# A change to a kernel

A Trainium2 kernel in raw Bass. Each change is traced through the code before it is run; then its result is given, and at the end why.

## The inputs

From the reference program:

~~~python
D_MODEL = 1024
BATCH = 1
SEQ = 512
DEPTH = 2
N_META = 16
CHUNK = 128
EPS = 1e-6
SSD_HEADS = 16
SSD_HEAD_DIM = 64
SSD_INNER = SSD_HEADS * SSD_HEAD_DIM
SSD_GROUPS = 4
SSD_STATE = 128
SSD_CONV = 4
SSD_XBC = SSD_INNER + 2 * SSD_GROUPS * SSD_STATE
RET_HEADS = 4
RET_QK_DIM = 256
RET_V_DIM = 256
RET_QK_WIDTH = RET_HEADS * RET_QK_DIM
RET_WIDTH = RET_HEADS * RET_V_DIM
SB_HEADS = 16
SB_HEAD_DIM = 64
SB_WIDTH = SB_HEADS * SB_HEAD_DIM
LRU_WIDTH = 1024
LRU_BLOCKS = 8
LRU_BLOCK = LRU_WIDTH // LRU_BLOCKS
LRU_CONV = 4
LRU_C = 8.0
FFN_DIM = 2816
FFN_CONV = 3
MIX0_IN = SSD_INNER + SSD_XBC + SSD_HEADS + 2 * RET_QK_WIDTH + 2 * RET_WIDTH
MIX0_OUT = SSD_INNER + RET_WIDTH
MIX1_IN = 3 * SB_WIDTH + 2 * LRU_WIDTH
MIX1_OUT = SB_WIDTH + LRU_WIDTH
kernel_name = 'hybrid_ssd_retention_stickbreak_rglru_block'
~~~

The reference program's inputs, by name, type and shape:

~~~text
x: float32 [1, 512, 1024]
meta_tokens: float32 [16, 1024]
l0_mix_norm: float32 [1024]
l0_w_in: float32 [1024, 7184]
l0_ssd_conv_w: float32 [4, 2048]
l0_ssd_conv_b: float32 [2048]
l0_ssd_dt_bias: float32 [16]
l0_ssd_a_log: float32 [16]
l0_ssd_d: float32 [16]
l0_ssd_norm: float32 [1024]
l0_ret_norm: float32 [1024]
l0_w_out: float32 [2048, 1024]
l0_ffn_norm: float32 [1024]
l0_ffn_w_in: float32 [1024, 5632]
l0_ffn_conv_w: float32 [3, 5632]
l0_ffn_conv_b: float32 [5632]
l0_ffn_w_out: float32 [2816, 1024]
l1_mix_norm: float32 [1024]
l1_w_in: float32 [1024, 5120]
l1_lru_conv_w: float32 [4, 1024]
l1_lru_conv_b: float32 [1024]
l1_lru_wa: float32 [8, 128, 128]
l1_lru_ba: float32 [1024]
l1_lru_wx: float32 [8, 128, 128]
l1_lru_bx: float32 [1024]
l1_lru_lambda: float32 [1024]
l1_w_out: float32 [2048, 1024]
l1_ffn_norm: float32 [1024]
l1_ffn_w_in: float32 [1024, 5632]
l1_ffn_conv_w: float32 [3, 5632]
l1_ffn_conv_b: float32 [5632]
l1_ffn_w_out: float32 [2816, 1024]
final_norm: float32 [1024]
~~~

## The kernel

This version passes the check below. Parts that the changes do not touch are left out, as marked.

~~~python
import concourse.bass as bass
from concourse import mybir
from contextlib import ExitStack
P = 128
D_MODEL, SEQ, N_META = 1024, 512, 16
T = SEQ + N_META
H2 = T // 2
FROM_MIX1, FROM_CONV1, FROM_OUT = 12, 14, N_META
KD = D_MODEL // P
EPS = 1e-6
SSD_HEADS, SSD_GROUPS, HEAD = 16, 4, 64
HPG = SSD_HEADS // SSD_GROUPS
RET_HEADS = 4
SB_SCALE = HEAD ** -0.5
# ... lines 15 to 19 left out
NT = 5
# ... lines 21 to 23 left out
CAUSAL = sum(WJ)
# ... lines 25 to 27 left out
BANKS = [(0, 512, 0), (1, 416, 512), (2, 416, 928)]
RET_PIECES = [(0, 0, 288, 0, 0, 0), (0, 288, 240, 1, 0, 288), (1, 128, 400, 2, 0, 528),
              (2, 256, 272, 1, 240, 928), (3, 384, 144, 0, 288, 1200), (4, 512, 16, 0, 432, 1344)]
SSD_OUT = (((0, 256, 0), (256, 272, 3)), ((0, 256, 1), (256, 272, 2)))
# ... lines 32 to 55 stand in the diff
                  ("ssd_cw", 64), ("ssd_cb", 16), ("ssd_norm", 8), ("ret_norm", 8),
                  ("f0_cw", 3 * 2 * KF), ("f0_cb", 2 * KF), ("f1_cw", 3 * 2 * KF), ("f1_cb", 2 * KF),
                  ("lru_cw", 32), ("lru_cb", 8), ("lru_ba", 8), ("lru_bx", 8), ("lru_lam", 8),
                  ("ssd_d", 16), ("ssd_dtb", 1), ("ssd_alog", 1)]:
# ... lines 60 to 67 left out
DT_ROWS, DT_GROUPS, DT_AT = 32, 4, 264
TQ = T // DT_GROUPS
EARLY = (tuple(range(8)), (0, 1, 2, 3, 8, 9, 10, 11))
LATE = tuple(tuple(k for k in range(16) if k not in e) for e in EARLY)
H_TILES = (slice(0, 1), slice(1, 2), slice(2, 4), slice(4, 6), slice(6, 8))
H_FIRST = {t.start: c for c, t in enumerate(H_TILES)}
ZEROS_AHEAD = 22
LAST_HALVES = (slice(N_META, N_META + 256), slice(N_META + 256, T))
OUT_RUNS = ((slice(0, 2), slice(2, 4), slice(4, 6), slice(6, 8)),
            (slice(0, 2), slice(2, 4), slice(4, 6), slice(6, 7), slice(7, 8)))
PIECE_BREAK = {0: 256, FROM_MIX1: 272}
# ... lines 79 to 88 left out
class Chain:
    def __init__(self, eng, sem):
        self.eng, self.sem, self.base, self.n = eng, sem, 0, 0
    def link(self, ins):
        ins.then_inc(self.sem, 1)
        self.n += 1
        self.eng.wait_ge(self.sem, self.base + self.n)
# ... lines 96 to 101 left out
def build(nc, x_h, vec_h, cst_h, dec_h, w_dt, w_ssd, w_ret, w_out0, w_fi0, w_fo0, w_l1, w_out1, w_fi1, w_fo1,
# ... lines 103 to 106 left out
    with ctx:
        def sb(name, shape, dt=f32, where=ctx):
            return where.enter_context(nc.sbuf_tensor(name, shape, dt))
# ... lines 110 to 121 left out
        late_eye = sb("late_eye", [P, P])
        ident, ones = cst[:, 0:P], cst[:, P:2 * P]
# ... lines 124 to 133 left out
        with scope() as mix:
            yT = sb("yT", [P, 16, T], f32, mix)
# ... lines 136 to 169 left out
                rq_lo = sb("rq_lo", [P, 2, T], f32r, s2)
                v_hi, v_lo = (sb(n, [P, LONG, 256], f32r, s2) for n in ("v_hi", "v_lo"))
                sdec_hi, sdec_lo = (sb(n, [P, OFF[LONG]], f32r, s2) for n in ("sdec_hi", "sdec_lo"))
# ... lines 173 to 179 stand in the diff
                sv_tok = [sb(f"sv_tok{s}", [P, NT, P], f32, s3) for s in range(2)]
                lbuf = sb("lbuf", [P, CAUSAL], f32, s3)
                reach = sb("reach", [P, CAUSAL], f32, s3)
                wts = [sb(f"wts{s}", [P, WTS], f32, s3) for s in range(2)]
                lt, lb = (sb(n, [P, T], f32, s3) for n in ("lt", "lb"))
# ... lines 185 to 196 left out
        sp_ = ctx.enter_context(nc.psum_tensor("small", [P, 4, 512], f32))
# ... lines 198 to 201 left out
        def pieces_of(t0):
            if T - t0 == 512:
                return [(0, t0, 512, 0)]
            at = PIECE_BREAK[t0]
            return [(0, t0, at - t0, 512 - (at - t0)), (1, at, T - at, 0)]
        def gout(s, t0=0):
            return flat(gp[s][:])[:, pieces_of(t0)[0][3]:pieces_of(t0)[0][3] + T - t0]
        sp_flat = flat(sp_[:])
        def pcol(name, c=0, n=1, rows=P):
            return vec[0:rows, bass.ds(COLS[name] + c, n)]
        cs_d = nc.dram_tensor("cs_scratch", [SSD_HEADS, T], f32, kind="Internal").ap()
# ... lines 213 to 220 left out
        v_seq, a_seq = sem("v_seq"), sem("a_seq")
# ... lines 222 to 249 left out
        z_done, l_done, reach_done, keys_done, wb_done, w_done, pv_done = (
            sem(n) for n in ("z_done", "l_done", "reach_done", "keys_done", "wb_done", "w_done", "pv_done"))
        lm_done, tvs_done, svmain_done, svtok_done, ysb_done, gu_done, gth_done, ylru_done = (
            sem(n) for n in ("lm_done", "tvs_done", "svmain_done", "svtok_done", "ysb_done", "gu_done", "gth_done", "ylru_done"))
        turned_in = sem("turned_in")
        prep_done, spl_done, spl_ln, zero_done = sem("prep_done"), sem("spl_done"), sem("spl_ln"), sem("zero_done")
        def send(eng, h, run):
            tiles, toks = OUT_RUNS[h][run], LAST_HALVES[h]
            eng.wait_ge(final_done, h * len(OUT_RUNS[0]) + run + 1)
            eng.dma_start(out[:, tiles, toks.start - N_META:toks.stop - N_META], yT[:, tiles, toks]).then_inc(out_done, 16)
        block = ctx.enter_context(nc.Block())
        @block.sync
        def _(sp):
            def unit(w, src, kt=KD):
                wait_count(sp, lo_done, w.v - 1)
                sp.dma_start(raw[w.par][:, 0:kt * P], src).then_inc(raw_in[w.par], 16)
            for c, tiles in enumerate(H_TILES):
                sp.dma_start(hT[:, tiles, :], x_h[:, tiles, :]).then_inc(h_in[c], 16)
# ... lines 268 to 280 left out
            def stream(base, n, src, kt=KD):
                with sp.Fori(0, n // 2) as i:
                    for s in range(2):
                        unit(At(2, i, base + s), src[2 * i + s], kt)
# ... lines 285 to 287 left out
            def turn_heads(i, b):
                if isinstance(i, int) and i == 0:
                    sp.wait_ge(zero_done, 1)
                for c, src, dst in ((0, qs[b % 2], q_turned), (1, ks[b % 2], k_turned)):
                    if isinstance(i, int):
                        t = At(10, i, T_L1 + 5 * b + c)
# ... lines 294 to 300 stand in the diff
                        if c == 4:
                            if isinstance(i, int):
                                sp.wait_ge(unit_done, W_L1)
# ... lines 304 to 330 left out
        def _(pe):
            def gemm(w, t, rhs_hi, rhs_lo, k0=0, kt=KD, first=True, last=True, ready=None, after=None, t0=0,
                     freed=None, psum=None, width=P):
                psum = gp[t.par] if psum is None else psum
                pe.wait_ge(lo_done, w.v + 1)
                if first:
                    wait_count(pe, pair_free[t.par], t.half)
                for k in range(kt):
                    if ready is not None:
                        pe.wait_ge(ready[0], ready[1] + k0 + k + 1)
                    cols = slice(k * P, k * P + width)
                    for n, (wp, rp) in enumerate(((whi, rhs_hi), (whi, rhs_lo), (wlo, rhs_hi))):
                        for h, q0, n_cols, c0 in pieces_of(t0):
                            ins = pe.matmul(psum[:, h, c0:c0 + n_cols], wp[w.par][:, cols], rp[:, k0 + k, q0:q0 + n_cols],
                                            start=first and k == 0 and n == 0,
# ... lines 346 to 348 left out
                    elif freed is not None:
                        ins.then_inc(freed, 1)
                    if after is not None:
# ... lines 352 to 361 left out
            def to_tokens(src, bank0, done):
                for i in range(NT):
                    for c in range(2):
                        ins = pe.transpose(sp_[0:SZ[i], bank0 + i // 2, (i % 2) * 256 + c * P:(i % 2) * 256 + (c + 1) * P],
                                           src[:, c, P * i:P * i + SZ[i]], ident)
                ins.then_inc(done, 1)
            def causal(keys, queries, done):
                for j, q0, n, b, c0, _ in PIECES:
                    ins = pe.matmul(sp_[0:SZ[j], b, c0:c0 + n], keys[:, P * j:P * j + SZ[j]], queries[:, q0:q0 + n],
                                    start=True, stop=True)
                ins.then_inc(done, 1)
            def ret_scores(r):
                pe.wait_ge(rlo_done, 2 * (r + 1))
                for j, q0, n, b, c0, _ in RET_PIECES:
                    for d in range(2):
                        for p, (kk, qq) in enumerate(((rk_hi, rq_hi), (rk_hi, rq_lo), (rk_lo, rq_hi))):
                            ins = pe.matmul(sp_[0:SZ[j], b, c0:c0 + n], kk[:, d, P * j:P * j + SZ[j]],
                                            qq[:, d, q0:q0 + n], start=d == 0 and p == 0, stop=d == 1 and p == 2)
                ins.then_inc(sc_done, 1)
            def zeros_ahead(n):
                pe.wait_ge(zeros_done, 1)
                for _ in range(n):
                    pe.matmul(sp_[:, 0, 0:448], eyes[:, 0:P], eyes[:], start=True, stop=True)
            def dt_products():
                pe.wait_ge(dtw_done, 1)
                for k in range(KD):
                    for g in range(DT_GROUPS):
                        ins = pe.matmul(sp_[DT_ROWS * g:DT_ROWS * (g + 1), 1, DT_AT:DT_AT + TQ], dtw[:, k, :],
                                        hT[:, k, TQ * g:TQ * (g + 1)], start=k == 0, stop=k == KD - 1,
                                        skip_group_check=True)
# ... lines 392 to 396 left out
            def dt_turned(k):
                if k == 2:
                    pe.wait_ge(cs_done, 1)
                    pe.wait_ge(third_done, 1)
                    for n, src in enumerate((dtx, csr)):
                        for i in range(NT):
                            ins = pe.transpose(sp_[0:SZ[i], 2, 80 * n + 16 * i:80 * n + 16 * i + 16],
                                               src[:, P * i:P * i + SZ[i]], ident[0:16, 0:16])
# ... lines 405 to 423 left out
            def ssd_values(g, c):
                pe.wait_ge(m_done, HPG * g + 2 * c + 2)
                for j in range(NT):
                    for q0, n, b in SSD_OUT[c]:
                        at, skip = max(q0, P * j), max(P * j - q0, 0)
                        if skip >= n:
                            continue
                        for e in range(2):
                            rows = slice(HEAD * e, HEAD * (e + 1))
                            ins = pe.matmul(sp_[rows, b, skip:n], x_dt[0:SZ[j], j, P * c + HEAD * e:P * c + HEAD * (e + 1)],
                                            dec[2 * c + e][0:SZ[j], OFF[j] + at - P * j:OFF[j] + q0 + n - P * j],
                                            start=j == 0, stop=P * (j + 1) >= min(q0 + n, T), skip_group_check=True)
# ... lines 436 to 451 left out
            def ret_values(c):
                for j in range(NT):
                    for q0, n, b in MIXED[c]:
                        at, skip = max(q0, P * j), max(P * j - q0, 0)
                        if skip >= n:
                            continue
                        cols, ch_ = slice(OFF[j] + at - P * j, OFF[j] + q0 + n - P * j), slice(c * P, (c + 1) * P)
# ... lines 459 to 461 left out
                        for p, (vv, ss) in enumerate(passes):
                            ins = pe.matmul(sp_[:, b, skip:n], vv[0:SZ[j], j, ch_], ss[0:SZ[j], cols],
                                            start=j == 0 and p == 0,
                                            stop=p == len(passes) - 1 and P * (j + 1) >= min(q0 + n, T),
                                            skip_group_check=True)
# ... lines 467 to 501 left out
            def project(wb, tb, rhs_hi, rhs_lo, kt, ready, per=2, t0=0, whole=True):
                def tile(i, s, first_pair):
                    for kh in range(per):
                        gemm(At(2 * per, i, wb + per * s + kh), At(2, i, tb + s), rhs_hi, rhs_lo, k0=kh * kt, kt=kt,
                             first=kh == 0, last=kh == per - 1, ready=ready if first_pair and s == 0 else None,
# ... lines 507 to 517 left out
                          after=norm_behind(n) if s == 0 else None, t0=t0)
                with pe.Fori(1, KF) as i:
                    for s in range(2):
                        hgemm(At(2, i, wb + s), At(2, i, tb + s), t0=t0)
# ... lines 522 to 539 stand in the diff
                ins.then_inc(z_done, 1)
            def to_keys(n, e):
                head = 2 * n + e
# ... lines 543 to 562 stand in the diff
            def values_first(n, b):
# ... lines 564 to 570 stand in the diff
                    q0 = max(N_META, P * j)
                    for e in range(2):
                        c = head_rows(e)
                        ins = pe.matmul(sp_[c, 3, q0 - N_META:512], sv_tok[b][:, j, c],
                                        wts[e][:, SB_OFF[j]:SB_OFF[j] + T - q0], start=j == 0,
                                        stop=j == NT - 1, skip_group_check=True)
                ins.then_inc(pv_done, 1)
            def gates(n, b, half_n):
                wait_count(pe, w_done, n)
                pe.wait_ge(xc_done, n + 1)
                pe.wait_ge(gw_in[b], 16 * (half_n + 1))
                for gate, pieces in enumerate(GATE_PIECES):
                    for t0, w, bk, c0 in pieces:
                        ins = pe.matmul(sp_[:, bk, c0:c0 + w], gw[b][:, gate * P:(gate + 1) * P], xc[:, t0:t0 + w],
                                        start=True, stop=True, skip_group_check=True)
                ins.then_inc(gates_done, 1)
            def v_out(n):
                wait_count(pe, ysb_done, n - 1)
                for i in range(4):
                    pe.transpose(sp_[:, 3, P * i:P * (i + 1)], vs[:, P * i:P * (i + 1)], ident)
                for e, (bk, c0) in enumerate(V_LAST):
                    ins = pe.matmul(sp_[0:N_META, bk, c0:c0 + HEAD], vs[:, SEQ:T], ident[:, HEAD * e:HEAD * (e + 1)],
                                    start=True, stop=True)
                ins.then_inc(tvs_done, 1)
            def l1_small(i, b, unit, k):
                n = 2 * i + b
                before = not (isinstance(n, int) and n == 0)
                if (unit, k) == (0, 3) and before:
                    to_keys(n - 1, 1)
                if (unit, k) == (1, 2):
                    gates(n, b, i)
# ... lines 602 to 609 stand in the diff
                    to_keys(n, 0)
                if (unit, k) == (3, 4):
                    scores(n, b, 1)
# ... lines 613 to 629 left out
            for c in range(KD):
                def after(k):
# ... lines 632 to 635 left out
                    if c == 7 and k == 0:
                        values_first(7, 1)
# ... lines 638 to 643 left out
            def last_sums(h, src, start, stop):
                for i in range(2):
                    at = LAST_HALVES[h].start + P * i
                    ins = pe.matmul(sp_[:, 2 * h, i:i + 1], src[:, at:at + P], ones[:, 0:1], start=start and i == 0,
                                    stop=stop, skip_group_check=True)
                return ins
            def last_spread(h):
                pe.wait_ge(finv_done, h + 1)
                for i in range(2):
                    ins = pe.matmul(sp_[:, 2 * h + 1, P * i:P * (i + 1)],
                                    frs[:, 2 * h + i:2 * h + i + 1].to_broadcast([P, P]), ident, start=True, stop=True)
                ins.then_inc(fbc_done, 1)
            def last_tile(h, after):
                t = At(0, 0, T_FO1 + KD - 1)
                wait_count(pe, pair_free[t.par], t.half)
                for k in range(KF):
# ... lines 660 to 662 left out
                    cols = slice(k % KH * P, (k % KH + 1) * P)
                    for n, (wp, rp) in enumerate(((whi, hid_hi), (whi, hid_lo), (wlo, hid_hi))):
# ... lines 665 to 684 left out
        def _(act):
            ch = Chain(act, a_seq)
            def split_hi(w, kt=KD):
                act.wait_ge(raw_in[w.par], 16 * (w.half + 1))
                wait_count(act, unit_done, w.v - 1)
                act.activation(whi[w.par][:, 0:kt * P], raw[w.par][:, 0:kt * P], ACT.Copy).then_inc(hi_done, 1)
                act.wait_ge(hi_done, w.v + 1)
            def gained(n, m):
                act.activation(hn_hi[:, m, :], hT[:, m, :], ACT.Copy, scale=pcol(NORMS[n], m)).then_inc(nhi_done, 1)
# ... lines 694 to 717 left out
            for n, dst in enumerate(squares):
# ... lines 719 to 723 left out
            act.activation(aexp[:], pcol("ssd_alog", rows=16), ACT.Exp).then_inc(aexp_done, 1)
            ch.link(act.activation(nspt[:], pcol("lru_lam", 0, 8), ACT.Abs))
            act.wait_ge(dtx_done, 1)
            ch.link(act.activation(dtl, dtx, ACT.Abs))
            act.activation(nspt[:], nspt[:], ACT.Exp, scale=-1.0)
            ch.link(act.activation(dtl, dtl, ACT.Exp, scale=-1.0))
# ... lines 730 to 732 left out
            def load_bc(g):
                src = cs_d[bass.ds(HPG * g, HPG), :].unsqueeze(0).to_broadcast([P, HPG, T])
                act.dma_start(cs_bc[:], src).then_inc(bc_in, 16)
# ... lines 736 to 744 left out
            def ssd_small(g, step):
# ... lines 746 to 751 left out
                if step == 2:
# ... lines 753 to 755 left out
                    act.activation(cbs[0:SZ[4], FULL:CAUSAL], sp_[0:SZ[4], 2, 416:432], ACT.Copy).then_inc(cbs_done, 1)
# ... lines 757 to 784 left out
            def ssd_stage(g):
                for c in range(6):
                    back = c == 0 and not (isinstance(g, int) and g < 2)
# ... lines 788 to 807 left out
            def ret_small(r, step):
                if step == 2:
                    act.wait_ge(vtok_done, r + 1)
                    act.activation(v_hi[:], v_tok[:, 0:LONG, :], ACT.Copy).then_inc(vhi_done, 1)
                if step == 3:
                    act.wait_ge(sdec_done, r + 1)
                    act.activation(sdec_hi[:], sdec[:, 0:OFF[LONG]], ACT.Copy).then_inc(sdhi_done, 1)
                if step == 5:
# ... lines 816 to 818 left out
                    for c in range(2):
                        act.wait_ge(o_done, 2 * r + c + 1)
                        for q0, n, b in MIXED[c]:
                            ins = act.activation(osq[:, c, q0:q0 + n], sp_[:, b, 0:n], ACT.Square)
# ... lines 823 to 831 left out
            for c in range(8):
                back = {0: SSD_GROUPS - 2, 6: SSD_GROUPS - 1}
                if c == 0:
                    ssd_small(SSD_GROUPS - 1, 0)
                if c in back:
                    ssd_small(back[c], 6)
                split_hi(At(8, 0, W_RET + c + 1))
                if c in back:
                    ssd_small(back[c], 7)
# ... lines 841 to 848 left out
            def rotated_hi(dst, count):
                act.wait_ge(rot_done, count)
                act.activation(dst[:], rot[:], ACT.Copy).then_inc(rhi_done, 1)
# ... lines 852 to 867 left out
            def y_early(L, wb):
                for k, y in enumerate(EARLY[L]):
# ... lines 870 to 873 left out
                    act.activation(hn_hi[:, k, :], yT[:, y, :], ACT.Copy).then_inc(yhi_done, 1)
                split_hi(At(0, 0, wb + 1))
            def y_late(L, tiles):
                for k in tiles:
                    act.activation(y_hi[:, k, :], yT[:, LATE[L][k], :], ACT.Copy).then_inc(yhi_done, 1)
# ... lines 879 to 886 left out
            def project(wb, tb, kt, n, per=2, following=True):
                def tile(i, s, m, last=False):
# ... lines 889 to 901 left out
                    else:
                        act.wait_ge(sq_done, KD * n + m + 1)
                        act.activation(hT[:, m, N_META:T], hT[:, m, N_META:T], ACT.Copy,
# ... lines 905 to 912 left out
            def ffn_in(wb, tb, L):
                n = slice(FROM_CONV1 * L, T)
# ... lines 915 to 917 left out
                def hid(i):
                    act.wait_ge(hidf_done, KF * L + i)
                    act.activation(hid_hi[:, i - 1, n], hidf[:, n], ACT.Copy).then_inc(hhi_done, 1)
# ... lines 921 to 940 left out
            project(W_FO0, T_FO0, KH, 2)
            split_hi(At(10, 0, W_L1 + 1))
            inverse_root(2)
# ... lines 944 to 955 stand in the diff
            def load_exp():
                act.activation(idle_a[:, 0:1], eps_col[:], ACT.Exp)
            def load_log_exp():
# ... lines 959 to 961 left out
            def weigh(n, e):
                wait_count(act, pv_done, n)
                late = wts[e][0:N_META, SB_OFF[1]:SB_OFF[1] + NT * WTS_STEP].rearrange("p (j c) -> p j c", c=WTS_STEP)
                for k, tiles in enumerate(SB_BANKS):
# ... lines 966 to 978 stand in the diff
                for gate, dst in enumerate((tr, ti)):
                    for t0, w, bk, c0 in GATE_PIECES[gate]:
                        ins = act.activation(dst[:, t0:t0 + w], sp_[:, bk, c0:c0 + w], ACT.Tanh, scale=0.5,
# ... lines 982 to 989 left out
            def l1_v(n, b):
                act.wait_ge(tvs_done, n + 1)
                wait_count(act, pv_done, n - 1)
                act.activation(sv_tok[b][:, 0:4, :], sp_[:, 3, :].rearrange("p (i c) -> p i c", c=P),
                               ACT.Copy).then_inc(svmain_done, 1)
            def l1_v_last(n, b):
                for e, (bk, c0) in enumerate(V_LAST):
                    ins = act.activation(sv_tok[b][0:N_META, 4, HEAD * e:HEAD * (e + 1)],
# ... lines 998 to 1006 stand in the diff
            def nsp_col(n):
                return nsp[:, bass.ds(n, 1)]
            for c in range(1, 5):
# ... lines 1010 to 1014 left out
            def l1_block(i, b, out=0, following=6, turn=None):
# ... lines 1016 to 1018 left out
                before = not (isinstance(n, int) and n == 0)
                if before:
                    weigh(n - 1, 1)
                else:
                    split(1)
                split(2)
                l1_gates(n)
# ... lines 1026 to 1038 stand in the diff
                weigh(n, 0)
                split(4)
                def last():
                    split(5)
                    if turn is not None:
# ... lines 1044 to 1058 left out
            act.wait_ge(pv_done, 8)
            l1_first_out(7)
# ... lines 1061 to 1073 left out
            for h, toks in enumerate(LAST_HALVES):
# ... lines 1075 to 1077 left out
                act.activation(hT[:, KD - 1, toks], hT[:, KD - 1, toks], ACT.Copy,
# ... lines 1079 to 1085 left out
        def _(ve):
            ch = Chain(ve, v_seq)
            def split_lo(w, kt=KD):
                ve.wait_ge(hi_done, w.v + 1)
                n = slice(0, kt * P)
# ... lines 1091 to 1097 left out
            def add_squares(n, m, s, first=False):
                ve.wait_ge(sq_done, KD * n + m + 1)
                if first:
# ... lines 1101 to 1107 left out
            def evacuate(w, t, dst, scale=None, t0=0):
                ve.wait_ge(unit_done, w.v + 1)
                if scale is None:
# ... lines 1111 to 1114 left out
            def conv(dst, src, taps, w0, b0, link, done, t0=0):
                dst = dst[:, t0:T] if t0 else dst
                link(ve.tensor_scalar(dst, src[:, t0 + taps - 1:taps - 1 + T], w0(taps - 1), b0, ALU.mult, ALU.add))
                for k in range(taps - 2, -1, -1):
                    ins = ve.scalar_tensor_tensor(dst, src[:, t0 + k:k + T], w0(k), dst, ALU.mult, ALU.add)
                    if k:
                        link(ins)
                ins.then_inc(done, 1)
            ve.memset(eyes[:], 0.0).then_inc(zeros_done, 1)
            for src in conv_in:
                ve.memset(src[:, 0:3], 0.0)
# ... lines 1126 to 1138 left out
            for n, src in enumerate(squares):
                ve.wait_ge(sq_done, 2 * n + 4)
                ch.link(ve.tensor_tensor(sums, sums, src, ALU.add))
# ... lines 1142 to 1145 left out
            def dt_in():
                ve.wait_ge(dtp_done, 1)
                for g in range(DT_GROUPS):
                    rows, cols = slice(DT_ROWS * g, DT_ROWS * g + SSD_HEADS), slice(TQ * g, TQ * (g + 1))
                    ins = ve.tensor_tensor(dtx[:, cols], sp_[rows, 1, DT_AT:DT_AT + TQ], rstd[rows, cols], ALU.mult)
                ins.then_inc(dtx0_done, 1)
                ve.wait_ge(dtx0_done, 1)
                ve.tensor_scalar(dtx, dtx, pcol("ssd_dtb", rows=16), None, ALU.add).then_inc(dtx_done, 1)
            def dt_sums():
                ve.wait_ge(dtl_done, 1)
                ch.link(ve.scalar_tensor_tensor(dtx, dtx, 0.0, dtl, ALU.max, ALU.add))
                ve.wait_ge(aexp_done, 1)
                ch.link(ve.tensor_scalar(dtl, dtx, aexp[:, 0:1], -1.0, ALU.mult, ALU.mult))
# ... lines 1159 to 1166 left out
            def ssd_conv(g, c):
# ... lines 1168 to 1174 left out
                conv(xcv[:, c, :], ub[:, c % 2, :], 4, lambda k: pcol("ssd_cw", 4 * ct + k), pcol("ssd_cb", ct),
                     ch.link, conv_done)
            def bc4(ap, n):
                return ap.unsqueeze(3).to_broadcast([n, ap.shape[1], HPG, HEAD])
# ... lines 1179 to 1261 left out
            for e in range(2):
                rows = slice(HEAD * e, HEAD * (e + 1))
# ... lines 1264 to 1351 left out
            def ret_small(r, step):
# ... lines 1353 to 1382 left out
                if step == 5:
                    ve.wait_ge(gs_done, 2 * (r + 1))
                    for c in range(2):
                        ve.wait_ge(osq_done, 2 * r + c + 1)
                        gain = pcol("ret_norm", 2 * r + c)
                        for q0, n, b in MIXED[c]:
                            ins = ve.scalar_tensor_tensor(yT[:, 8 + 2 * r + c, q0:q0 + n], sp_[:, b, 0:n], gain,
                                                          gr[:, c, q0:q0 + n], ALU.mult, ALU.mult)
                        ins.then_inc(yg_done, 1)
                    ve.tensor_tensor(acc[:], osq[:, 0, :], osq[:, 1, :], ALU.add).then_inc(osum_done, 1)
                if step == 7:
                    ve.wait_ge(ors_done, r + 1)
                    ve.wait_ge(yg_done, 2 * (r + 1))
                    for c in range(2):
                        y = yT[:, 8 + 2 * r + c, :]
                        ins = ve.tensor_tensor(y, y, acc[:], ALU.mult)
                    ins.then_inc(yret_done, 1)
            def ret_stage(r):
                for c in range(8):
                    split_lo(At(8, r, W_RET + c + 1))
                    if c == 0:
                        ret_tile(r - 1, 7)
                        if isinstance(r, int) and r == 1:
                            rotated_lo(rq_lo, rq_hi, 1)
                            rotate(0, kr, 3, ch.link)
# ... lines 1408 to 1416 left out
                    if c == 4:
                        rotate(r, qr, 1, ch.link)
                    if c == 6:
                        rotate(r, kr, 3, ch.link)
            for c in range(8):
                ssd_slot(SSD_GROUPS - 1, c, At(8, 0, W_RET + c + 1),
                         lambda t: ssd_tile(SSD_GROUPS - 1, 5) if t < 0 else ret_tile(0, t), lambda t: None)
                if c == 7:
                    ve.wait_ge(tab_in, 32)
                    rotate(0, qr, 1, ch.link)
# ... lines 1427 to 1435 left out
            def y_low(dst_hi, dst_lo, k, y, count):
                ve.wait_ge(yhi_done, count + k + 1)
                ve.tensor_tensor(dst_lo[:, k, :], yT[:, y, :], dst_hi[:, k, :].bitcast(f32),
                                 ALU.subtract).then_inc(ylo_done, 1)
            def y_early(L, between):
                for k, y in enumerate(EARLY[L]):
# ... lines 1442 to 1444 left out
            def y_late(L, tiles):
                for k in tiles:
# ... lines 1447 to 1460 left out
            def project(wb, tb, kt, n, per=2, following=True, t0=0):
                def tile(i, s, m, last=False):
# ... lines 1463 to 1471 left out
                    add_squares(n, m, s, first=isinstance(m, int) and m == 0)
# ... lines 1473 to 1481 left out
            def ffn_in(wb, tb, L):
                t0 = FROM_MIX1 * L
                kept = slice(FROM_CONV1 * L, T)
                def f_conv(i, half, dst, done):
# ... lines 1486 to 1490 left out
                    conv(dst[:], ubf[half], 3, lambda k: pcol(f"f{L}_cw", 3 * ct + k), pcol(f"f{L}_cb", ct),
                         ch.link, done, t0=FROM_CONV1 * L)
# ... lines 1493 to 1504 left out
                ch.link(ins)
# ... lines 1506 to 1528 left out
            ffn_in(W_FI0, T_FI0, 0)
            project(W_FO0, T_FO0, KH, 2)
            split_lo(At(10, 0, W_L1 + 1))
# ... lines 1532 to 1545 stand in the diff
            def l1_tile(i, b, c):
                n = 2 * i + b
                w, t = At(10, i, W_L1 + 5 * b + c), At(10, i, T_L1 + 5 * b + c)
# ... lines 1549 to 1554 left out
                dst = (qs[b % 2][:], ks[b % 2][:], vs, gt, ubx[:, 3:3 + T])[c]
                t0 = FROM_MIX1 if c in (0, 3) else 0
                evacuate(w, t, dst[:, t0:T], SB_SCALE if c == 0 else None, t0=t0)
            def lru_in(i, b):
# ... lines 1559 to 1562 left out
                conv(xc, ubx, 4, lambda k: pcol("lru_cw", 4 * n + k), pcol("lru_cb", n), ch.link, xc_done)
            def gelu_in(n):
                wait_count(ve, ylru_done, n)
                ch.link(ve.tensor_tensor(ge, gt, gt, ALU.mult))
                ch.link(ve.tensor_scalar(ge, ge, 0.044715, 1.0, ALU.mult, ALU.add))
                ve.tensor_tensor(ge, ge, gt, ALU.mult).then_inc(gu_done, 1)
            def lru_var(n):
                ve.wait_ge(la_done, n + 1)
                ve.scalar_tensor_tensor(ti, ti, 1.0, xc, ALU.add, ALU.mult)
                ch.link(ve.tensor_tensor(lb[:], la, la, ALU.mult))
                ch.link(ve.scalar_tensor_tensor(lb[:], lb[:], 1.0, lt[:], ALU.add, ALU.mult))
                ve.tensor_scalar(lb[:], lb[:], 0.0, None, ALU.min).then_inc(lb_done, 1)
            def gelu_out(n):
                ve.wait_ge(gth_done, n + 1)
                ch.link(ve.scalar_tensor_tensor(ge, ge, 1.0, gt, ALU.add, ALU.mult))
            def lru_out(n):
# ... lines 1579 to 1581 left out
                ch.link(ve.tensor_tensor_scan(acc[:], la, lb[:], 0.0, ALU.mult, ALU.add))
                ve.scalar_tensor_tensor(yT[:, 8 + n, :], ge, 0.5, acc[:], ALU.mult, ALU.mult).then_inc(ylru_done, 1)
# ... lines 1584 to 1588 left out
            def l1_block(i, b, out=0, following=6, turn=None):
# ... lines 1590 to 1597 left out
                before = not (isinstance(n, int) and n == 0)
# ... lines 1599 to 1603 left out
                if not before:
                    split(1)
                if before:
# ... lines 1607 to 1611 left out
                if not before:
                    split(3)
                soft(n, 0, (lambda: split(3)) if before else None)
# ... lines 1615 to 1620 left out
                if turn is not None:
# ... lines 1622 to 1650 left out
            for h, toks in enumerate(LAST_HALVES):
# ... lines 1652 to 1662 left out
                for tiles in OUT_RUNS[h]:
                    n = tiles.stop - tiles.start
                    ve.tensor_tensor(yT[:, tiles, toks], hT[:, tiles, toks],
# ... lines 1666 to 1668 left out
        def _(po):
# ... lines 1670 to 1683 left out
            for s in range(2):
                po.memset(qs[s][:, 0:FROM_MIX1], 0.0)
            po.memset(gt[:, 0:FROM_MIX1], 0.0)
            po.memset(ubx[:, 0:3], 0.0)
            for s in range(2):
# ... lines 1689 to 1695 stand in the diff
    import numpy as np
    import concourse.bacc as bacc
    from concourse.bass_utils import run_bass_kernel_spmd as run
    a = {k: np.asarray(v) for k, v in inputs.items()}
    def units(w, cols, kts):
        res = []
        for c in cols:
            k0 = 0
            for kt in kts:
                blk = w[k0 * P:(k0 + kt) * P, c:c + P]
                res.append(blk.reshape(kt, P, P).transpose(1, 0, 2).reshape(P, kt * P))
                k0 += kt
# ... lines 1708 to 1711 left out
    def rows(v):
# ... lines 1713 to 1717 left out
    parts = {"mix0": per_channel(a["l0_mix_norm"]), "ffn0": per_channel(a["l0_ffn_norm"]),
# ... lines 1719 to 1727 left out
             "ssd_dtb": rows(a["l0_ssd_dt_bias"]), "ssd_alog": rows(a["l0_ssd_a_log"])}
# ... lines 1729 to 1742 left out
    z0, x0, b0, c0 = 0, 1024, 2048, 2560
    dt0, q0 = 3072, 3088
    ssd_cols = [c for g in range(SSD_GROUPS) for c in (x0 + 256 * g, x0 + 256 * g + P, b0 + P * g, c0 + P * g,
                                                       z0 + 256 * g, z0 + 256 * g + P)]
    ret_cols = [q0 + 1024 * n + 256 * r + P * d for r in range(RET_HEADS) for n in range(4) for d in range(2)]
# ... lines 1748 to 1750 left out
    def out_units(w, layer):
        rows = w.reshape(16, P, D_MODEL)
        return np.concatenate([units(rows[list(half)].reshape(-1, D_MODEL), oc, [KD])
# ... lines 1754 to 1761 left out
    named = {f"in_{n}": v for n, v in enumerate(arrays)}
# ... lines 1763 to 1768 left out
~~~

## The check

Each version is built for the chip and then run in the instruction-level simulator with its race detector on. The run must end, and the outputs must be finite and agree with the reference within bounds. A version can fail by a data race, a semaphore race, a deadlock, NaN or inf, wrong values, a read of memory that it has not written, or a refusal by the build. The simulator fills memory that was never written with NaN and refuses most reads of bytes that still belong to an earlier tile. The race detector takes semaphore waits and drains, with what follows from them, as order. Queue order serves between TensorE's matmuls and transposes, except in the row-tile case below; on another engine it does not order a compute instruction's write after an earlier compute instruction's read, whatever the distance. It also counts as data races, when nothing orders them, two engines on one PSUM bank and 32-partition quadrant, reads included; two matmuls from different row tiles of one tiling mode into one bank and quadrant; and two Pool instructions in which different Q7 cores both read or both write the same 16 partitions, the cores being counted from each operand's start partition. A wait on an engine's compute instruction covers its earlier compute instructions. Most reads of SBUF or PSUM bytes last written under another tensor's name are refused, padding included.

## Change 1, to the kernel above

~~~diff
--- before.py
+++ after.py
@@ -32,24 +32,24 @@
 MIXED = (((0, 256, 0), (256, 272, 1)), ((0, 256, 2), (256, 272, 3)))
 LONG = 3
 LOG_EXP_SET = 6
-V_LAST = ((1, 416), (2, 432))
+V_LAST = ((2, 336), (2, 400))
 FIRST = slice(480, 480 + 16)
 GATE_PIECES = (((0, 280, 0, 0), (280, 248, 1, 0)), ((0, 280, 2, 0), (280, 248, 1, 248)))
-SB_ROWS = ((400, 528, 0, 0), (272, 400, 528, 528), (144, 272, 1024, 928), (16, 144, 1296, 1200), (0, 16, 1440, 1344))
-SB_PIECES = [(400, 0, 512, 0, 0), (144, 0, 272, 2, 0), (16, 0, 144, 2, 272), (0, 0, N_META, 2, 416),
-             (400, 512, N_META, 1, 0), (272, 0, 400, 1, N_META)]
-SB_RUNS = ((1024, 432, 928, SB_ROWS[2:]), (0, 928, 0, SB_ROWS[:2]))
-SB_MASKS = ((0, 400, 0, 112), (1, 0, 112, N_META), (1, 288, 0, P), (2, 144, 0, 288))
-SB_TURNED = 272
+SB_ROWS = ((400, 528, 0), (144, 272, 528), (16, 144, 800), (0, 16, 944), (272, 400, 960))
+SB_RUNS = ((0, 528, SB_ROWS[:1]), (528, 832, SB_ROWS[1:]))
+SB_PIECES = [(400, 0, 512, 0, 0, True), (144, 0, 272, 1, 16, True), (16, 0, 144, 1, 288, False),
+             (0, 0, 16, 1, 432, False), (272, 64, 336, 2, 0, True), (400, 512, 16, 1, 0, False),
+             (272, 0, 64, 1, 448, False)]
+SB_MASKS = ((0, 400, 0, 112), (1, 0, 112, N_META), (1, 160, 0, 288), (2, 208, 0, P))
+SB_OWN, SB_FIRST_ROWS = (800, 528, 960, 0), 944
 SB_NEVER = 2.0 ** 100
 KEY_AT, LATE_AT = (0, 592, 1024, 1280), 512
 WTS_STEP = 400
 WTS = 512 + 5 * WTS_STEP
 SB_OFF = [0] + [512 + WTS_STEP * j for j in range(4)]
 SB_FIRST = slice(WTS - WTS_STEP, WTS - WTS_STEP + N_META)
-SB_BANKS = (((0, 512, 0),), ((1024, 256, SB_OFF[2] + N_META), (1280, 128, SB_OFF[3] + N_META)),
-            ((592, 384, SB_OFF[1] + N_META),))
-SB_ORDER = (0, 2, 1)
+SB_BANKS = (((0, 512, 0),), ((592, 384, SB_OFF[1] + N_META),),
+            ((1024, 256, SB_OFF[2] + N_META), (1280, 128, SB_OFF[3] + N_META)))
 COLS = {}
 _n = 0
 for _name, _k in [("mix0", KD), ("ffn0", KD), ("mix1", KD), ("ffn1", KD), ("final", KD),
@@ -173,7 +173,7 @@
             with scope() as s3:
                 qs = [sb(f"qs{s}", [P, T], f32, s3) for s in range(2)]
                 ks = [sb(f"ks{s}", [P, T], f32, s3) for s in range(2)]
-                q_turned, k_turned = (sb(n, [P, SB_TURNED], f32, s3) for n in ("q_turned", "k_turned"))
+                q_turned, k_turned = (sb(n, [P, T], f32, s3) for n in ("q_turned", "k_turned"))
                 vs, gt, xc, tr = vr[:, 0, :], vr[:, 1, :], gr[:, 0, :], gr[:, 1, :]
                 ubx = ub[:, 0, 0:3 + T]
                 gw = [sb(f"gw{s}", [P, 2 * P], f32, s3) for s in range(2)]
@@ -294,7 +294,7 @@
                         sp.wait_ge(pair_free[t.par], t.half + 1)
                     for e in range(2):
                         sp.dma_start(dst[HEAD * (1 - e):HEAD * (2 - e), :],
-                                     src[HEAD * e:HEAD * (e + 1), 0:SB_TURNED]).then_inc(turned_in, 16)
+                                     src[HEAD * e:HEAD * (e + 1), :]).then_inc(turned_in, 16)
             def l1_pair(i):
                 for b in range(2):
                     for c in range(5):
@@ -522,18 +522,16 @@
             project(W_OUT0 + KD, T_OUT0 + KD, y_hi, y_lo, KD, (ylo_done, KD), per=1)
             ffn_in(W_FI0, T_FI0, 1)
             project(W_FO0, T_FO0, hid_hi, hid_lo, KH, (hlo_done, 0))
-            def scores(n, b, e, behind=None):
+            def scores(n, b, e):
                 if e == 0:
                     pe.wait_ge(turned_in, 64 * (n + 1))
-                for q0, k0, w, bk, c0 in SB_PIECES:
-                    if e == 1 and c0 == 0:
-                        pe.wait_ge(wb_done, 3 * n + SB_ORDER.index(bk) + 1)
-                    at = HEAD * (e if bk < 2 else 1 - e)
-                    kk, qq = (ks[b], qs[b]) if bk < 2 else (k_turned, q_turned)
+                else:
+                    pe.wait_ge(wb_done, n + 1)
+                for q0, k0, w, bk, c0, first in SB_PIECES:
+                    at = HEAD * (1 - e if bk == 1 else e)
+                    kk, qq = (k_turned, q_turned) if bk == 1 else (ks[b], qs[b])
                     pe.matmul(sp_[:, bk, c0:c0 + w], qq[at:at + HEAD, q0:q0 + P],
-                              kk[at:at + HEAD, k0:k0 + w], start=c0 == 0, stop=True, skip_group_check=True)
-                if behind is not None:
-                    behind()
+                              kk[at:at + HEAD, k0:k0 + w], start=first, stop=True, skip_group_check=True)
                 for bk, c0, e0, w in SB_MASKS:
                     ins = pe.matmul(sp_[:, bk, c0:c0 + w], never[:], eyes[:, e0:e0 + w], start=False, stop=True,
                                     skip_group_check=True)
@@ -543,20 +541,18 @@
                 if e == 0:
                     pe.wait_ge(svtok_done, n + 1)
                 pe.wait_ge(reach_done, head + 1)
-                for tiles in ((0,), (2, 3), (1,)):
+                for tiles in ((0,), (1,), (2, 3)):
                     if tiles == (1,):
                         for j in range(1, NT):
-                            _, w, _, at = SB_ROWS[4 - j]
-                            c0 = LATE_AT + N_META * (j - 1)
-                            pe.transpose(sp_flat[0:N_META, c0:c0 + P], reach[:, at + w - N_META:at + w], late_eye[:])
-                        _, _, _, at = SB_ROWS[4]
+                            at, c0 = SB_OWN[j - 1] + P * j, LATE_AT + N_META * (j - 1)
+                            pe.transpose(sp_flat[0:N_META, c0:c0 + P], reach[:, at:at + N_META], late_eye[:])
                         c0 = LATE_AT + N_META * 4
-                        pe.transpose(sp_flat[0:N_META, c0:c0 + P], reach[:, at:at + N_META], ident)
+                        pe.transpose(sp_flat[0:N_META, c0:c0 + P], reach[:, SB_FIRST_ROWS:SB_FIRST_ROWS + N_META],
+                                     ident)
                     for j in tiles:
                         for i in range(j, 4):
-                            _, _, _, at = SB_ROWS[3 - i]
-                            c0 = KEY_AT[j] + P * (i - j)
-                            ins = pe.transpose(sp_flat[:, c0:c0 + P], reach[:, at + P * j:at + P * (j + 1)], ident)
+                            at, c0 = SB_OWN[i] + P * j, KEY_AT[j] + P * (i - j)
+                            ins = pe.transpose(sp_flat[:, c0:c0 + P], reach[:, at:at + P], ident)
                     ins.then_inc(keys_done, 1)
             def head_rows(e):
                 return slice(HEAD * e, HEAD * (e + 1))
@@ -564,7 +560,7 @@
                 pe.wait_ge(w_done, n + 1)
                 for e in range(2):
                     c = head_rows(e)
-                    pe.matmul(sp_[c, 1, FIRST], sv_tok[b][:, 0, c], wts[e][:, SB_FIRST], start=False, stop=True,
+                    pe.matmul(sp_[c, 2, FIRST], sv_tok[b][:, 0, c], wts[e][:, SB_FIRST], start=False, stop=True,
                               skip_group_check=True)
             def values(n, b):
                 for j in range(NT):
@@ -602,8 +598,9 @@
                 if (unit, k) == (1, 5):
                     pe.wait_ge(tri_done, n + 1)
                     v_out(n)
-                    scores(n, b, 0, (lambda: values_first(n - 1, 1 - b)) if before else None)
+                    scores(n, b, 0)
                     if before:
+                        values_first(n - 1, 1 - b)
                         pe.wait_ge(svmain_done, n + 1)
                         values(n - 1, 1 - b)
                 if (unit, k) == (3, 2):
@@ -944,12 +941,12 @@
             act.wait_ge(spl_done, 1)
             def soft(n, e, between, behind=None):
                 act.wait_ge(z_done, 2 * n + e + 1)
-                for z0, w, at, _ in SB_RUNS:
-                    ins = act.activation(lbuf[:, at:at + w], sp_flat[:, z0:z0 + w], ACT.Abs)
+                for at, w, _ in SB_RUNS:
+                    ins = act.activation(lbuf[:, at:at + w], sp_flat[:, at:at + w], ACT.Abs)
                 ch.link(ins)
                 ch.link(act.activation(lbuf[:], lbuf[:], ACT.Exp, scale=-1.0))
                 between()
-                for _, w, at, _ in SB_RUNS:
+                for at, w, _ in SB_RUNS:
                     act.activation(lbuf[:, at:at + w], lbuf[:, at:at + w], ACT.Ln, bias=1.0).then_inc(l_done, 1)
                 if behind is not None:
                     behind()
@@ -966,13 +963,10 @@
                     act.wait_ge(keys_done, 3 * (2 * n + e) + k + 1)
                     for c0, w, at in tiles:
                         ins = act.activation(wts[e][:, at:at + w], sp_flat[:, c0:c0 + w], ACT.Exp, scale=-1.0)
-                    if k == 2:
+                    if k == 1:
                         ins = act.activation(late[:, :, 0:N_META], sp_flat[0:N_META, LATE_AT:LATE_AT + NT * N_META]
                                              .rearrange("p (j c) -> p j c", c=N_META), ACT.Exp, scale=-1.0)
-                    if e == 0:
-                        ins.then_inc(wb_done, 1)
-                if e == 1:
-                    ins.then_inc(w_done, 1)
+                ins.then_inc((wb_done, w_done)[e], 1)
             def l1_gates(n):
                 act.wait_ge(gates_done, n + 1)
                 wait_count(act, lm_done, n)
@@ -998,9 +992,8 @@
                                          sp_[0:N_META, bk, c0:c0 + HEAD], ACT.Copy)
                 ins.then_inc(svtok_done, 1)
             def l1_first_out(n):
-                act.activation(yT[:, n, 0:N_META], sp_[:, 1, FIRST], ACT.Copy)
+                act.activation(yT[:, n, 0:N_META], sp_[:, 2, FIRST], ACT.Copy)
             def l1_heads_out(n):
-                act.wait_ge(pv_done, n + 1)
                 act.activation(yT[:, n, N_META:T], sp_[:, 3, :], ACT.Copy).then_inc(ysb_done, 1)
             def hb_col(gate, n):
                 return hb[:, gate, bass.ds(n, 1)]
@@ -1026,13 +1019,13 @@
                 l1_v(n, b)
                 def between():
                     l1_v_last(n, b)
-                    if before:
-                        l1_first_out(n - 1)
-                    else:
+                    if not before:
                         split(3)
                 def behind():
                     if before:
                         split(3)
+                        act.wait_ge(pv_done, n)
+                        l1_first_out(n - 1)
                         l1_heads_out(n - 1)
                 load_log_exp()
                 soft(n, 0, between, behind)
@@ -1532,14 +1525,14 @@
             inverse_root(2)
             def soft(n, e, between=None):
                 first = 2 * (2 * n + e)
-                for k, (z0, w, at, rows) in enumerate(SB_RUNS):
+                for k, (at, w, rows) in enumerate(SB_RUNS):
                     ve.wait_ge(l_done, first + k + 1)
-                    ch.link(ve.scalar_tensor_tensor(lbuf[:, at:at + w], sp_flat[:, z0:z0 + w], 0.0, lbuf[:, at:at + w],
+                    ch.link(ve.scalar_tensor_tensor(lbuf[:, at:at + w], sp_flat[:, at:at + w], 0.0, lbuf[:, at:at + w],
                                                     ALU.min, ALU.subtract, reverse1=True))
                     if k == 1 and between is not None:
                         between()
-                    for _, keys, c0, m0 in rows:
-                        back = slice(m0 + keys - 2, m0 - 1 if m0 else None, -1)
+                    for _, keys, c0 in rows:
+                        back = slice(c0 + keys - 2, c0 - 1 if c0 else None, -1)
                         ins = ve.tensor_tensor_scan(reach[:, back], sp_flat[:, c0 + keys - 1:c0:-1], lbuf[:, back],
                                                     SB_NEVER, ALU.add, ALU.add)
                 ins.then_inc(reach_done, 1)
@@ -1689,7 +1682,7 @@
                 po.memset(sv_tok[s][:, 4, :], 0.0)
                 for at in SB_OFF[1:] + [SB_FIRST.start]:
                     po.memset(wts[s][:, at:at + N_META], 0.0)
-            for _, keys, _, at in SB_ROWS:
+            for _, keys, at in SB_ROWS:
                 ins = po.memset(reach[:, at + keys - 1:at + keys], SB_NEVER)
             ins.then_inc(zero_done, 1)
 def kernel(**inputs):
~~~

### Trace

1. The diff, in order.
- Constants: V_LAST moves to bank 2, columns 336 and 400. SB_ROWS drops its separate PSUM offsets, so PSUM and SBUF use one layout. SB_RUNS becomes 0..528 and 528..1360. SB_PIECES gains a `first` flag. SB_MASKS, SB_OWN, SB_FIRST_ROWS and the SB_BANKS order change with it.
- q_turned and k_turned grow from 272 to T = 528 columns, and the turning DMA copies whole rows.
- `scores`: one wait on wb_done, turned heads now used for bank 1, no `behind`.
- `to_keys`: tile order 0, 1, (2,3), with offsets from SB_OWN.
- `values_first`: FIRST moves to bank 2, and the call moves after `scores` has finished.
- ACT `soft` and `weigh`: offsets; wb_done now counts once per head pair.
- `l1_first_out` reads bank 2 and moves from `between` to `behind`. The pv_done wait leaves `l1_heads_out` for `behind`.
- VectorE `soft` and the Pool memset loop follow the new tuples.

2. Layout. Do the pieces fill 0..1360 once? Bank 0 holds 0..512. In bank 1, column 0 (16 wide) gives 512..528, column 16 (272) gives 528..800, 288 (144) gives 800..944, 432 (16) gives 944..960 and 448 (64) gives 960..1024. Bank 2 columns 0..336 give 1024..1360. SB_ROWS starts at 0, 528, 800, 944 and 960 with widths 528, 272, 144, 16 and 400, which matches and sums to 1360.

3. Flags. Only one piece per bank has `start`, and it is that bank's first. All outputs span 128 partitions. By the Trainium skill's PSUM page, first_mm clears the bits of the whole bank in the quadrants written, so the later False pieces overwrite and the masks then accumulate. V_LAST at 336..464 and FIRST at 480..496 stay clear of 0..336. V_LAST data survive the bit clear, and `values_first` finds FIRST's bits clear after bank 2's start. The values are as intended.

4. Masks. The 144 tile's diagonal is key 144, at 528+144 = 672, bank 1 column 160. The 16 tile's region starts at 288, and 160+288 = 448 ends with it and the 0 tile. The 272 tile's diagonal is 960+272 = 1232, bank 2 column 208. SB_MASKS agrees.

5. Row tiles. Head e of the turned copies lies at rows `HEAD * (1 - e)`. Bank 1 uses `1 - e`, banks 0 and 2 use e, so each bank sees one row tile per call. The e = 1 call waits for wb_done n+1, counted after `weigh(n, 0)`. That count follows keys_done, reach_done and the e = 0 reads, so the overwrite is ordered.

6. SB_OWN. Tile i = 0..3 maps to 800, 528, 960, 0. The late transposes read `SB_OWN[j-1] + P*j`. The width of tile j-1 is 128j+16, so its last 16 columns begin at 128j. Correct. The tiles (0), (1), (2,3) match the new SB_BANKS, with the late part at k == 1.

7. Turned buffers. The DMA now reads columns 0..528 of qs and ks. Pool zeroes `qs[s][:, 0:FROM_MIX1]`, `sp.wait_ge(zero_done, 1)` stands before the first turn, and `evacuate` fills the rest. The growth is 2 x 1024 bytes per partition; the total cannot be formed from the printed lines.

8. `values_first`. Who touches bank 2 while it runs? Take n = 1 at (unit, k) = (1, 5): `v_out(1)`, then `scores(1, 1, 0)`, whose last mask does `ins.then_inc(z_done, 1)`, making z_done 3. Only then does `values_first(0, 0)` run. It waits `pe.wait_ge(w_done, n + 1)`, that is w_done >= 1, which `weigh(0, 1)` supplied at the head of ACT's block 1, before `l1_v`. ACT's `soft(1, 0)` waits z_done >= 3 and then issues Abs over 528..1360, which reads bank 2 on all 128 partitions; `l1_v_last` in `between` reads bank 2 as well.

9. Could another wait order step 8? The z_done increment sits on the mask, ahead of the two FIRST matmuls, and a wait covers earlier instructions only. ACT's next wait on PE is `act.wait_ge(pv_done, n)` in `behind`, after the Abs. In the other direction, the PE waits before `values_first` only for w_done, which ACT counted before these reads. So a TensorE write and ScalarE reads in bank 2, same quadrants, have no order. Columns 480..496 are disjoint from those read, but the Trainium skill's PSUM page says collisions go by bank and quadrant, not by address. In the version before, `behind()` ran the two matmuls ahead of the masks, so z_done covered them. The removed position was what ordered them.

10. `l1_first_out` in `behind`. Both Ln instructions increment l_done before `behind`. After the second, VectorE's run 1 reads `sp_flat` 528..1360, bank 2 included, while ACT reads `sp_[:, 2, FIRST]`. ACT waits there only for pv_done, a PE count. Two engines reading one bank and quadrant is a counted conflict, and nothing printed orders these two.

11. `to_keys(n, 0)`. It waits svtok_done (counted in `between`) and reach_done (from VectorE after l_done). Neither is after `l1_first_out`, and its transposes for tiles (2, 3) write 1024..1408, bank 2. That pair lacks order too. No split printed after `l1_first_out` and before `weigh` could cover it, since split(3) comes first in `behind`.

12. Deadlock. ACT's `behind` waits pv_done n, given by `values(n-1)`, which needs svmain_done n+1 from `l1_v`, already past. `weigh(n, 0)` waits pv_done n likewise. At the end `act.wait_ge(pv_done, 8)` precedes the last outputs. No cycle.

13. Forecast. The arithmetic and layout hold, so wrong values are unlikely. From n = 1 on, the relocated `values_first` in step 8 writes bank 2 unordered against ACT's reads, and this is the first conflict met. Steps 10 and 11 add two more. The lack of order holds on every schedule, so a data race on a PSUM bank is the expected result.

Verdict before the run: it fails with a data race (chance of passing: 7 in 100).

### Result

The version failed with a data race.

~~~text
PsumBankConflict: PSUM bank conflict (core 0): Activation READ(small) and the earlier PE WRITE(small) both use PSUM bank 6, partitions 0-31, and nothing orders them: the earlier instruction is PE instruction #7838 and engine Activation is only synchronized with PE instructions through #7837.
Prior Instruction I-5412 :  PE Matmult wait:S[w_done]>=1 out=[dt.float32@small_set+1504:[[2048, 64], [1, 16]]] in=[dt.float32@wts0_set+2112:[[2512, 128], [1, 16]], dt.float32@sv_tok0_set:[[640, 128], [1, 64]]] start_tensor_calc=False stop_tensor_calc=True tile_size=(128, 64) tile_position=(0, 0) 
Current Instruction I-9269 : ACT Activation out=[dt.float32@lbuf_set+528:[[1360, 128], [1, 832]]] in=[dt.float32@small_set+528:[[2048, 128], [1, 832]], 0, 1, 0] func=ActivationFunctionType.Abs  update:S[a_seq]++1
~~~

## Trying a fix

Step 8: ACT's Abs (`lbuf` +528, 832 columns) covers PE only through #7837, the `z_done` mask; #7838 is the `values_first` matmul at bank 2's column 480. The pair must precede the masks, and steps 10 and 11 need `l1_first_out` ahead of the Ln instructions, so both return.

~~~diff
--- before.py
+++ after.py
@@ -523,5 +523,5 @@
             ffn_in(W_FI0, T_FI0, 1)
             project(W_FO0, T_FO0, hid_hi, hid_lo, KH, (hlo_done, 0))
-            def scores(n, b, e):
+            def scores(n, b, e, behind=None):
                 if e == 0:
                     pe.wait_ge(turned_in, 64 * (n + 1))
@@ -533,4 +533,6 @@
                     pe.matmul(sp_[:, bk, c0:c0 + w], qq[at:at + HEAD, q0:q0 + P],
                               kk[at:at + HEAD, k0:k0 + w], start=first, stop=True, skip_group_check=True)
+                if behind is not None:
+                    behind()
                 for bk, c0, e0, w in SB_MASKS:
                     ins = pe.matmul(sp_[:, bk, c0:c0 + w], never[:], eyes[:, e0:e0 + w], start=False, stop=True,
@@ -599,7 +601,6 @@
                     pe.wait_ge(tri_done, n + 1)
                     v_out(n)
-                    scores(n, b, 0)
+                    scores(n, b, 0, (lambda: values_first(n - 1, 1 - b)) if before else None)
                     if before:
-                        values_first(n - 1, 1 - b)
                         pe.wait_ge(svmain_done, n + 1)
                         values(n - 1, 1 - b)
@@ -1020,5 +1021,7 @@
                 def between():
                     l1_v_last(n, b)
-                    if not before:
+                    if before:
+                        l1_first_out(n - 1)
+                    else:
                         split(3)
                 def behind():
@@ -1026,5 +1029,4 @@
                         split(3)
                         act.wait_ge(pv_done, n)
-                        l1_first_out(n - 1)
                         l1_heads_out(n - 1)
                 load_log_exp()
~~~

`z_done` then covers the FIRST matmuls, and `l_done`, hence `reach_done`, covers the FIRST read before VectorE or `to_keys` enters bank 2. Bank 2's `start` piece still precedes `values_first`, and the masks miss columns 480 to 496. No count changes and no wait is added, so a new deadlock is unlikely. The remaining risk is a fault of the new layout, or in left-out lines, that this conflict hid. Chance of passing: 88 in 100.

The patched version passed the check.

The run confirms that the two moves pass together; neither was tested alone, and the patched version was not run on a chip. The patch cures the fault by putting order back. It gives up the later places of `values_first` and `l1_first_out`, and keeps the new layout and the single `wb_done` count. "must precede the masks" is too strong: a wait of ACT ahead of the Abs that covers the FIRST matmuls is enough for that pair. `z_done` could ride on the last of them instead, or another semaphore could count them. In the same way "need `l1_first_out` ahead of the Ln instructions" is too strong: that is one way to order the FIRST read, and further waits between it and the accesses of VectorE and the PE would be another.

## Why change 1 failed

The rule is that a wait on an engine's compute instruction covers that engine's compute instructions up to the one that increments, and that PSUM conflicts go by bank and quadrant, as the Trainium skill's PSUM page and the check have it. Before the change, `behind()` stood ahead of `SB_MASKS`, with FIRST in bank 1. A chip is exposed as well: that page says a TensorE write and a ScalarE read on one bank and quadrant at once raise `PSUM_COLLISION` and return wrong data.

The trace in hindsight. Steps 8 and 9 decided it. Step 9 has two false phrases. The first is "the PE waits before `values_first` only for w_done". `tri_done`, `ysb_done` (`n - 1`) and `turned_in` are also waited there, as printed. None of them is counted after the reads by Abs and `l1_v_last` in that block. The second is that ACT's next wait on PE is the one for `pv_done`: `split(3)` stands ahead of it in `behind`, and it likely goes through the printed `split_hi`, which waits for `unit_done`. That wait also comes after the Abs, so the conclusion stands. Step 10's "ACT waits there only for `pv_done`" is false in the same way, since `split(3)` stands between the Ln instructions and `l1_first_out` there too. VectorE's part of that split comes after its run 1 read, but the waits printed in `split_hi` are for earlier units' counts, the DMA and ACT's own `hi_done`, and none of these needs that read to have finished.

Steps 10 and 11 name further conflicts around `l1_first_out`. No message shows them, so they follow from the printed lines alone. The patched version has neither: it reads FIRST in `between`, ahead of both Ln instructions, and `reach_done` follows from their `l_done`. The passing run also bears out the layout, flag and deadlock checks for the lines that the patch left alone.

To carry over. When a matmul is moved past the instruction that increments a semaphore, check which reader relied on that wait to cover it, and compare by PSUM bank and quadrant, not by columns.
